# A change to a kernel

A Trainium2 kernel in raw Bass. Each change is traced through the code before it is run; then its result is given, and at the end why.

## The inputs

From the reference program:

~~~python
D_MODEL = 1024
BATCH = 1
SEQ = 256
DEPTH = 1
N_BRANCH = 4
BRANCH_W = D_MODEL // 4
HEAD_DIM = 64
POOL_WINDOWS = (2, 4, 8, 16)
POOL_GROUP = BRANCH_W // len(POOL_WINDOWS)
FOX_HEADS = BRANCH_W // HEAD_DIM
DSA_HEADS = BRANCH_W // HEAD_DIM
IDX_HEADS = 4
IDX_DIM = 64
DSA_TOPK = 256
CONV_W = 31
CONV_CH = BRANCH_W
N_GROUPS = 4
EXPERTS_PER_GROUP = 4
N_EXPERTS = N_GROUPS * EXPERTS_PER_GROUP
TOP_K_INNER = 2
D_FF_EXPERT = D_MODEL // 2
Q_BLOCK = 128
LN_EPS = 1e-5
NEG_INF = -1e30
DEEPNORM_ALPHA = (2.0 * DEPTH) ** 0.25
DEEPNORM_BETA = (8.0 * DEPTH) ** -0.25
SPLIT_SIZES = (
    BRANCH_W,
    FOX_HEADS * HEAD_DIM,
    FOX_HEADS * HEAD_DIM,
    FOX_HEADS * HEAD_DIM,
    FOX_HEADS,
    DSA_HEADS * HEAD_DIM,
    HEAD_DIM,
    HEAD_DIM,
    IDX_HEADS * IDX_DIM,
    IDX_DIM,
    IDX_HEADS,
    2 * CONV_CH,
    N_BRANCH * D_MODEL,
)
P_TOTAL = sum(SPLIT_SIZES)
kernel_name = "hybrid_pool_fox_dsa_conv_hmoe_deepnorm"
def setup_inputs(seed: int = 0) -> dict:
    key = jax.random.key(seed)
    ks = jax.random.split(key, 32)
    L, D = DEPTH, D_MODEL
    f32 = jnp.float32
    nrm = lambda k, shape, s: (jax.random.normal(k, shape, f32) * s)
    return {
        "x": nrm(ks[0], (BATCH, SEQ, D), 1.0),
        "ln_in_g": 1.0 + nrm(ks[1], (D,), 0.05),
        "ln_in_b": nrm(ks[2], (D,), 0.05),
        "w_in": nrm(ks[3], (L, D, P_TOTAL), D ** -0.5),
        "b_forget": 3.0 + nrm(ks[4], (L, FOX_HEADS), 0.5),
        "b_gate": nrm(ks[5], (L, N_BRANCH * D), 0.1),
        "pool_w": nrm(ks[6], (L, len(POOL_WINDOWS), POOL_GROUP, POOL_GROUP), POOL_GROUP ** -0.5),
        "pool_scale": 1.0 + nrm(ks[7], (L, BRANCH_W), 0.1),
        "conv_dw": nrm(ks[8], (L, CONV_W, CONV_CH), CONV_W ** -0.5),
        "conv_b": nrm(ks[9], (L, CONV_CH), 0.02),
        "conv_ln_g": 1.0 + nrm(ks[10], (L, CONV_CH), 0.05),
        "conv_ln_b": nrm(ks[11], (L, CONV_CH), 0.05),
        "w_branch": nrm(ks[12], (L, N_BRANCH, BRANCH_W, D), BRANCH_W ** -0.5),
        "w_out": nrm(ks[13], (L, D, D), D ** -0.5 * DEEPNORM_BETA),
        "ln1_g": 1.0 + nrm(ks[14], (L, D), 0.05),
        "ln1_b": nrm(ks[15], (L, D), 0.05),
        "router_g": nrm(ks[16], (L, D, N_GROUPS), D ** -0.5),
        "router_g_b": nrm(ks[17], (L, N_GROUPS), 0.01),
        "router_e": nrm(ks[18], (L, D, N_EXPERTS), D ** -0.5),
        "router_e_b": nrm(ks[19], (L, N_EXPERTS), 0.01),
        "expert_w_gate": nrm(ks[20], (L, N_EXPERTS, D, D_FF_EXPERT), D ** -0.5),
        "expert_w_up": nrm(ks[21], (L, N_EXPERTS, D, D_FF_EXPERT), D ** -0.5),
        "expert_w_down": nrm(ks[22], (L, N_EXPERTS, D_FF_EXPERT, D), D_FF_EXPERT ** -0.5 * DEEPNORM_BETA),
        "ln2_g": 1.0 + nrm(ks[23], (L, D), 0.05),
        "ln2_b": nrm(ks[24], (L, D), 0.05),
    }
def setup_inputs(seed=0):
    import zlib
    import numpy as np
    out = dict(_drawn_inputs(seed))
    spreads = {}
    factors = {'b_forget': 37.096,
     'b_gate': 3.403,
     'conv_b': 5.38,
     'conv_ln_g': 3.383,
     'conv_ln_b': 5.323,
     'router_g_b': 24.32,
     'router_e_b': 24.201}
    for name, (base, spread) in spreads.items():
        noise = np.random.default_rng([zlib.crc32(name.encode()), seed]).standard_normal(out[name].shape)
        drawn = base * np.exp(spread * noise) if base else spread * noise
        out[name] = __import__('jax').numpy.asarray(drawn.astype(out[name].dtype))
    for name, factor in factors.items():
        out[name] = (out[name] * factor).astype(out[name].dtype)
    return out
~~~

## The kernel

This version passes the check below. Parts that the changes do not touch are left out, as marked.

~~~python
import concourse.bass as bass
from concourse import mybir
from contextlib import ExitStack
def hybrid_trunk_kernel(nc: bass.Bass, a: dict, out: bass.AP):
    F32 = mybir.dt.float32
    I32 = mybir.dt.int32
    ALU = mybir.AluOpType
    ACT = mybir.ActivationFunctionType
    AX = mybir.AxisListType
    P = 128
    T, D = a["x"].shape[1], a["x"].shape[2]
    TB = T // P
    KC = D // P
    HALF = 512
# ... lines 15 to 22 left out
    NE = a["router_e"].shape[2]
    EPG = NE // NG
    DFF = a["expert_w_gate"].shape[3]
    FC = DFF // P
    PAIRS = NE // 2
    GROUPS = NE // 4
    BODY = 4
    CAP = 64
    PASSES = T // CAP
# ... lines 32 to 36 left out
    ALPHA = 2.0 ** 0.25
# ... lines 38 to 40 left out
    sizes = dict(pool=BW, fq=BW, fk=BW, fv=BW, ff=NH, dq=BW, dk=DH, dv=DH, iq=BW, ik=DH, iw=NH,
                 conv=2 * BW, gate=NB * D)
    col, at = {}, 0
    for name, n in sizes.items():
        col[name] = at
        at += n
    x_v = a["x"][0].rearrange("(t p) d -> p t d", p=P)
# ... lines 48 to 55 stand in the diff
    for name, src in (("ln_in_g", a["ln_in_g"].rearrange("(c p) -> c p", p=P)),
                      ("ln_in_b", a["ln_in_b"].rearrange("(c p) -> c p", p=P)),
                      ("conv_dw", a["conv_dw"][0].rearrange("w (c p) -> (w c) p", p=P)),
                      ("pool_scale", a["pool_scale"][0].rearrange("(c p) -> c p", p=P)),
# ... lines 60 to 70 left out
    with ctx:
        def sb(name, shape, dt=F32):
            return ctx.enter_context(nc.sbuf_tensor(name, shape, dt))
        def sem(name):
            return ctx.enter_context(nc.semaphore(name))
        SLOTS = 6
        RING = 8
# ... lines 78 to 80 left out
        ring = sb("ring", [P, RING, KC * HALF])
# ... lines 82 to 85 left out
        def early(part, shape, rows=P):
# ... lines 87 to 99 left out
        lnp = sb("lnp", [P, 2, D])
        hn = sb("hn", [P, TB, D])
        work = sb("work", [P, TB, D])
# ... lines 103 to 105 left out
        ident = sb("ident", [P, P])
# ... lines 107 to 150 left out
        lg = early(2, [TB, NG + NE])
        xg = early(2, [KC, 2 * P])
        rt = early(2, [16, TB, NE])
        rq = early(2, [5, TB * (NG + NE)])
        rv = early(2, [3, TB * (NG + 1)])
        rankp = early(2, [PASSES * GROUPS + 1, TB, 4])
        wpair = early(2, [PASSES * PAIRS + 1, TB, 2])
        wcur = early(2, [TB, 2])
        wslot = early(2, [1])
        silu_g = early(2, [DFF])
        assert place[2] <= KC * HALF
# ... lines 162 to 166 left out
        disp = moe_rounded(TB * 4 * CAP).rearrange("p (t e s) -> p t e s", t=TB, e=4)
        comb = moe_rounded(2 * TB * P).rearrange("p (i n) -> p i n", i=2)
        yhi = moe_rounded(D)
        ylo = moe_rounded(D)
# ... lines 171 to 178 stand in the diff
        bank = ctx.enter_context(nc.psum_tensor("bank", [P, 8, HALF], F32))
        def pair_bank(i):
            return bank[:, i:i + 2, :].rearrange("p a (j k) -> p (a j) k", j=2)
        s_x = [sem(f"x_loaded{t}") for t in range(TB)]
# ... lines 183 to 187 left out
        s_lnp = sem("ln_params_loaded")
# ... lines 189 to 220 left out
        s_idx = sem("indexer_scores_in_psum")
# ... lines 222 to 256 left out
        s_h1 = sem("layer1_output_ready")
        s_rtT = sem("router_logits_by_channel_in_psum")
# ... lines 259 to 264 left out
        s_tot = sem("expert_totals_in_psum")
        s_tab = sem("tables_ready")
        s_np = sem("passes_known")
        s_h1hi = sem("layer1_output_rounded")
        s_h1lo = sem("layer1_output_rest_rounded")
        m_zero = sem("first_merge_operands_cleared")
# ... lines 271 to 278 stand in the diff
        m_u = sem("expert_up_in_psum")
        m_silu = sem("expert_silu_done")
        m_h = sem("expert_hidden_ready")
        m_hT = sem("expert_hidden_turned")
# ... lines 283 to 288 stand in the diff
        m_ylo = sem("expert_output_rest_rounded")
        m_c = sem("combined_in_psum")
        m_acc = sem("residual_sum_begun_or_added_to")
        s_dch = sem("vector_chain")
# ... lines 293 to 300 left out
        FRONT = {"s_idx": (0, 2), "s_dsa": (1, 4), "s_fox": (2, 1), "s_val": (3, 2), "s_conv": (4, 1),
# ... lines 302 to 313 left out
        def loaded(eng, name):
            eng.wait_ge(s_slot[SLOT[name]], LOADED[name])
        def rounded_slot(s):
            return rounded[s][:, :].rearrange("p (k n) -> p k n", n=HALF)
# ... lines 318 to 325 left out
        QUARTER = KC * HALF // 4
# ... lines 327 to 330 left out
        USED = {"s_idx": (s_unit, 2), "s_dsa": (s_unit, 4), "s_fox": (s_unit, 6), "s_val": (s_unit, 8),
                "s_conv": (s_unit, 10)}
        USED.update({f"g{t}": (s_gate, 2 * t + 2) for t in range(8)})
        USED.update({f"wb{q}": (s_up, 8 * q + 8) for q in range(2)})
        def slot_free(eng, name):
# ... lines 336 to 348 stand in the diff
                eng.dma_start(expert_slot(s)[:, e], src[:, e]).then_inc(s_slot[s], 8 * 2)
        @block.sync
        def _(sp):
            for t in range(TB):
                sp.dma_start(work[:, t, :], x_v[:, t, :]).then_inc(s_x[t], 16)
            d = slot("s_idx", IDXC)
# ... lines 355 to 369 left out
            def load_bgate(t):
# ... lines 371 to 374 left out
                sp.dma_start(bgate[:, t % 2, :],
                             a["b_gate"][0][c:c + HALF].partition_broadcast(P)).then_inc(s_bg[t % 2], 16)
            for t in range(8):
# ... lines 378 to 380 left out
                sp.dma_start(slot(f"g{t}"), w_in[:, :, c:c + HALF]).then_inc(s_slot[SLOT[f"g{t}"]], 16)
# ... lines 382 to 404 left out
            def load_pairs(body, half, first):
                for n in range(first, BODY * 6):
                    pair, part = divmod(n, 6)
                    before, bpart = divmod(n - RING + BODY * 6, 6)
                    sp.wait_ge(PART_USED[bpart], body * BODY + before - BODY + 1)
# ... lines 410 to 412 left out
            sp.wait_ge(s_np, 1)
# ... lines 414 to 418 left out
            sp.wait_ge(s_h1, TB)
            sp.dma_start(ln1p[:, 0, :], a["ln2_g"][0].partition_broadcast(P)).then_inc(s_lnp, 16)
            sp.dma_start(ln1p[:, 1, :], a["ln2_b"][0].partition_broadcast(P)).then_inc(s_lnp, 16)
            sp.wait_ge(s_fin, 1)
            sp.dma_start(out_v[:, 0, :], work[:, 0, :]).then_inc(s_out, 16)
            sp.wait_ge(s_fin, 2)
            sp.dma_start(out_v[:, 1, 0:HALF], work[:, 1, 0:HALF]).then_inc(s_out, 16)
            sp.wait_ge(s_fin2, 1)
            sp.dma_start(out_v[:, 1, HALF:D], work[:, 1, HALF:D]).then_inc(s_out, 16)
            sp.wait_ge(s_out, 16 * 3)
        @block.gpsimd
        def _(pool):
            n = [0]
            def link(ins):
                n[0] += 1
                ins.then_inc(s_pch, 1)
                pool.wait_ge(s_pch, n[0])
# ... lines 436 to 457 left out
            def affine(t, dst, lnp, done):
                link(pool.tensor_tensor(dst[:, t, :], work[:, t, :], lnp[:, 0, :], ALU.mult))
                pool.tensor_tensor(dst[:, t, :], dst[:, t, :], lnp[:, 1, :], ALU.add).then_inc(done, 1)
# ... lines 461 to 463 left out
            pool.dma_start(rbias[:, 0:NG], a["router_g_b"][0].partition_broadcast(P)).then_inc(s_small, 16)
            pool.dma_start(rbias[:, NG:NG + NE], a["router_e_b"][0].partition_broadcast(P)).then_inc(s_small, 16)
# ... lines 466 to 468 left out
            pool.wait_ge(s_lnp, 32)
# ... lines 470 to 477 left out
            for name in ("s_val", "s_conv"):
                for q in range(4):
                    c = slice(q * QUARTER, (q + 1) * QUARTER)
                    pool.wait_ge(s_whi[name], q + 1)
                    pool.tensor_tensor(rounded[SLOT[name]][:, c], ring[:, SLOT[name], c],
                                       rounded[ROUNDED_AT[name]][:, c], ALU.subtract).then_inc(s_wlo[name], 1)
            def tile_rest(t):
                for q in range(4):
                    c = slice(q * QUARTER, (q + 1) * QUARTER)
                    pool.wait_ge(s_hi, 4 * t + q + 1)
                    pool.tensor_tensor(rounded[SLOT[f"g{t}"]][:, c], ring[:, SLOT[f"g{t}"], c],
                                       rounded[tile_part(t, 0)][:, c], ALU.subtract).then_inc(s_lo[1], 1)
            def gate_bias(t):
# ... lines 491 to 494 left out
                pool.tensor_tensor(g, g, bgate[:, t % 2, :].unsqueeze(1).broadcast_to([P, TB, HALF]),
                                   ALU.add).then_inc(s_gbias, 1)
# ... lines 497 to 500 left out
            for q in range(4):
                c = slice(q * QUARTER, (q + 1) * QUARTER)
                pool.wait_ge(s_wbhi, q + 1)
                pool.tensor_tensor(rounded[SLOT["wb1"]][:, c], ring[:, SLOT["wb1"], c],
                                   rounded[WB_PART[1][0]][:, c], ALU.subtract).then_inc(s_wblo[1], 1)
            for j in range(2):
                for q in range(4):
                    c = slice(q * QUARTER, (q + 1) * QUARTER)
                    pool.wait_ge(s_wohi, 4 * j + q + 1)
                    pool.tensor_tensor(rounded[SLOT[f"wo{j}"]][:, c], ring[:, SLOT[f"wo{j}"], c],
                                       rounded[WO_PART[j][0]][:, c], ALU.subtract).then_inc(s_wolo, 1)
            pool.wait_ge(s_mix, 4 * NB)
            pool.memset(comb[:, :, :].bitcast(F32), 0.0).then_inc(m_zero, 1)
            pool.memset(moe_r[:, moe_at[0] - 2 * D:moe_at[0]].bitcast(F32), 0.0).then_inc(m_ylo, 1)
            pool.wait_ge(s_lnp, 64)
# ... lines 516 to 525 stand in the diff
            link(pool.tensor_tensor(o, o, ln1p[:, 0, HALF:D], ALU.mult))
            pool.tensor_tensor(o, o, ln1p[:, 1, HALF:D], ALU.add).then_inc(s_fin2, 1)
        @block.scalar
        def _(act):
# ... lines 530 to 534 left out
            def turned_rows(t, turned, bk, gain, bias, done, k0=0):
                act.wait_ge(turned, t + 1)
                for k in range(k0, k0 + KC // 2):
                    c = k - k0
                    last = act.activation(hT[:, k, t * P:(t + 1) * P],
                                          bank[:, bk + 2 * t + k0 // (KC // 2), c * P:(c + 1) * P],
                                          ACT.Identity, bias=vcol[:, ROW[bias] + k:ROW[bias] + k + 1],
                                          scale=vcol[:, ROW[gain] + k:ROW[gain] + k + 1])
                last.then_inc(done, 1)
# ... lines 544 to 556 stand in the diff
                return bank[:, unit_bank[name], :].rearrange("p (c t) -> p c t", c=2)
            def relu(b):
                act.wait_ge(s_idx, b + 1)
# ... lines 560 to 564 left out
            act.activation(iqT[:, :, :], u, ACT.Copy).then_inc(s_uout["iq"], 1)
            u = unit("ikdk")
            for src, dst in ((slice(0, DH), ikT), (slice(DH, P), dkT)):
                for half in (slice(0, DH), slice(DH, P)):
                    last = act.activation(dst[half, :], u[src, 0, :], ACT.Copy)
# ... lines 570 to 572 left out
            act.activation(hT_part[0], hT[:, :, :], ACT.Copy).then_inc(s_hThi, 1)
            def unit_rounded(name, used=None):
                if used:
                    act.wait_ge(s_unit, used)
                loaded(act, name)
# ... lines 578 to 583 left out
            act.activation(misc[:, :, :], u[:, :, 0:DH + 2 * NH], ACT.Copy).then_inc(s_uout["misc"], 1)
            relu(0)
            act.wait_ge(s_ls, 1)
            act.activation(fs[:, 2], fs[:, 1], ACT.Exp, scale=-1.0).then_inc(s_lsa, 1)
            u = unit("dq")
            act.activation(dqT[:, :, :], u, ACT.Copy, scale=SCALE).then_inc(s_uout["dq"], 1)
# ... lines 590 to 604 left out
            act.activation(fqT[:, :, :], u, ACT.Copy, scale=SCALE).then_inc(s_uout["fq"], 1)
            u = unit("fk")
            act.activation(fkT[:, :, :], u, ACT.Copy).then_inc(s_uout["fk"], 1)
            unit_rounded("s_conv", 6)
            u = unit("fv")
            act.activation(fv[:, :, :], u, ACT.Copy).then_inc(s_uout["fv"], 1)
# ... lines 611 to 620 left out
            def turned(kc):
# ... lines 622 to 627 left out
                act.activation(probT[:, kc, :], bank[:, 6, :], ACT.Copy).then_inc(s_pTo, 1)
            def branch(i):
                act.wait_ge(s_pv, 2 * (i + 1))
                act.activation(brT[:, 1 + i], bank[:, 7, :].rearrange("p (j t) -> p j t", j=2),
                               ACT.Copy).then_inc(s_att, 1)
            def gate_out(t, b):
# ... lines 634 to 636 left out
                act.activation(g[:, b, nb, :], bank[:, b, :], ACT.Copy).then_inc(s_gout, 1)
# ... lines 638 to 640 left out
            act.activation(poolv[:, :, PADP:PADP + T], u, ACT.Copy).then_inc(s_uout["pool"], 1)
# ... lines 642 to 696 left out
            act.dma_start(ln1p[:, 0, :], a["ln1_g"][0].partition_broadcast(P)).then_inc(s_lnp, 16)
            act.dma_start(ln1p[:, 1, :], a["ln1_b"][0].partition_broadcast(P)).then_inc(s_lnp, 16)
            act.wait_ge(s_czT, 1)
            for c in range(2):
                last = act.activation(brT[:, 3, c, :], bank[:, 7, c * T:(c + 1) * T], ACT.Silu,
                                      bias=vcol[:, ROW["conv_ln_b"] + c:ROW["conv_ln_b"] + c + 1],
                                      scale=vcol[:, ROW["conv_ln_g"] + c:ROW["conv_ln_g"] + c + 1])
# ... lines 704 to 713 left out
            def merged_rounded(i):
                act.wait_ge(s_mT, i + 1)
                act.activation(merged_part[0][:, 2 * i:2 * i + 2, :],
                               bank[:, 4 + i % 2, :].rearrange("p (c t) -> p c t", c=2), ACT.Copy)\
                    .then_inc(s_mTo, 1)
            def w_out_rounded(j, quarters):
                loaded(act, f"wo{j}")
                for q in quarters:
                    c = slice(q * QUARTER, (q + 1) * QUARTER)
                    act.activation(rounded[WO_PART[j][0]][:, c], ring[:, SLOT[f"wo{j}"], c], ACT.Copy)\
# ... lines 724 to 734 left out
            turned_rows(0, s_zT, 4, "ln1_g", "ln1_b", s_h1Ta)
            root(1)
            turned_rows(0, s_zT, 4, "ln1_g", "ln1_b", s_h1Ta, KC // 2)
# ... lines 738 to 770 stand in the diff
            root(1)
            act.wait_ge(s_shift, 1)
            act.activation(work[:, 1, HALF:D], acc[:, 1, HALF:D], ACT.Identity, bias=mv[:, 1, 5:6],
                           scale=mv[:, 1, 4:5]).then_inc(s_zlast, 1)
        @block.tensor
        def _(pe):
            def stay_warm(bk, n):
                for _ in range(n):
                    pe.transpose(bank[:, bk, 0:P], ident[:, :], ident[:, :])
# ... lines 780 to 782 left out
            pe.transpose(bank[:, 4, 0:NIN], vrows[0:NIN, :], ident[0:NIN, 0:NIN]).then_inc(s_vT, 1)
            def turn_rows(ready, bk, done):
                for t in range(TB):
                    pe.wait_ge(ready, t + 1)
                    for k in range(KC):
                        c = k % (KC // 2)
                        last = pe.transpose(bank[:, bk + 2 * t + k // (KC // 2), c * P:(c + 1) * P],
                                            work[:, t, k * P:(k + 1) * P], ident[:, :])
# ... lines 791 to 871 left out
            pe.transpose(bank[:, 7, 0:NROW], vrows[:, :], ident[0:NROW, 0:NROW]).then_inc(s_vT, 1)
# ... lines 873 to 1052 left out
            for t in range(TB):
# ... lines 1054 to 1059 left out
                last.then_inc(s_rtT, 1)
            for t in range(TB):
                pe.wait_ge(s_rtTo, t + 1)
                last = pe.transpose(bank[:, 2, t * 32:t * 32 + NG + NE], lgT[0:NG + NE, t * P:(t + 1) * P],
                                    ident[0:NG + NE, 0:NG + NE])
# ... lines 1065 to 1068 left out
            o = bank[:, 1, 0:TB * NE]
            pe.matmul(o[:, 0:TB * NE], tri[:, P:2 * P], mask.rearrange("p t e -> p (t e)"),
                      start=True, stop=False)
            pe.matmul(o[:, NE:2 * NE], tri[:, 2 * P:3 * P], mask[:, 0, :], start=False, stop=True)\
                .then_inc(s_rank, 1)
            pe.matmul(bank[:, 7, 0:NE], tri[:, 2 * P:3 * P], mask[:, 0, :], start=True, stop=False)
            pe.matmul(bank[:, 7, 0:NE], tri[:, 2 * P:3 * P], mask[:, 1, :], start=False, stop=True)\
                .then_inc(s_tot, 1)
            def gather(b):
                for k in (2 * b, 2 * b + 1):
                    for t in range(TB):
                        for part in (h1hi, h1lo):
                            last = pe.matmul(bank[:, 2 + b % 2, (k % 2) * 2 * P:(k % 2 + 1) * 2 * P],
                                             part[:, t, k * P:(k + 1) * P],
# ... lines 1083 to 1089 stand in the diff
                        last = pe.matmul(bank[:, MERGED_IN[2 * half + t], :], comb[:, before % 2, t * P:(t + 1) * P],
                                         part[:, half * HALF:(half + 1) * HALF], start=(part is yhi),
                                         stop=(part is ylo))
                    last.then_inc(m_c, 1)
            pe.wait_ge(m_disp, 1)
            pe.wait_ge(s_h1hi, TB)
# ... lines 1096 to 1105 stand in the diff
            npass = pe.value_load(npass_i[0:1, 0:1], min_val=1, max_val=PASSES)
            with pe.Fori(0, pe.snap(npass * (PAIRS // BODY))) as body:
                for j in range(BODY):
                    it = body * BODY + j
                    group = body * (BODY // 2) + j // 2
                    def weights(part):
                        load = 6 * j + part
                        s = load % RING
                        each = BODY * 6 // RING
                        pe.wait_ge(s_slot[s], body * (32 * each) + FIRST[s] + 32 * (load // RING + 1))
# ... lines 1116 to 1171 stand in the diff
        @block.vector
        def _(dve):
            n = [0]
            def chain(ins):
# ... lines 1176 to 1178 left out
            def link(ins):
                dve.wait_ge(s_dch, chain(ins))
# ... lines 1181 to 1183 left out
            def row_var(t, parts):
                link(dve.bn_aggr(mv[:, t, 0:2], stats[:, t, 0:parts, :]))
                dve.tensor_scalar(mv[:, t, 2:3], mv[:, t, 1:2], EPS, None, ALU.add).then_inc(s_var, 1)
            def row_stats(t, src, width):
                parts = (width + HALF - 1) // HALF
# ... lines 1189 to 1202 left out
            for t in range(TB):
                inverse_std(t)
                normalise(t, work[:, t, :], work[:, t, :]).then_inc(s_z, 1)
# ... lines 1206 to 1220 left out
            dve.tensor_tensor(hT_part[1], hT[:, :, :], hT_part[0], ALU.subtract).then_inc(s_hTlo, 1)
# ... lines 1222 to 1234 left out
            dve.tensor_scalar(fs[:, 3], fs[:, 2], 1.0, None, ALU.add).then_inc(s_ls, 1)
# ... lines 1236 to 1257 left out
            def tile_rest(t):
                for q in range(4):
                    c = slice(q * QUARTER, (q + 1) * QUARTER)
                    dve.wait_ge(s_hi, 4 * t + q + 1)
                    dve.tensor_tensor(rounded[SLOT[f"g{t}"]][:, c], ring[:, SLOT[f"g{t}"], c],
                                      rounded[tile_part(t, 0)][:, c], ALU.subtract).then_inc(s_lo[0], 1)
# ... lines 1264 to 1266 left out
            dve.scalar_tensor_tensor(out=fs[:, 5], in0=fs[:, 0], scalar=0.0, in1=fs[:, 4],
                                     op0=ALU.min, op1=ALU.subtract).then_inc(s_lsb, 1)
# ... lines 1269 to 1281 left out
            dve.scalar_tensor_tensor(out=fbias1[:, :, :], in0=pair_bank(0), scalar=-1.0,
                                     in1=causal[:, :].unsqueeze(1).broadcast_to([P, NH, T]),
                                     op0=ALU.mult, op1=ALU.add).then_inc(s_cumo, 1)
# ... lines 1285 to 1345 left out
            dve.tensor_tensor(hpad[:, :, PADC:PADC + T], bank[:, 3, :].rearrange("p (c t) -> p c t", c=2),
                              glu[:, :, :], ALU.mult).then_inc(s_uout["conva"], 1)
# ... lines 1348 to 1395 left out
            for q in range(4):
                c = slice(q * QUARTER, (q + 1) * QUARTER)
                link(dve.tensor_copy(rounded[WB_PART[0][0]][:, c], ring[:, SLOT["wb0"], c]))
                dve.tensor_tensor(rounded[SLOT["wb0"]][:, c], ring[:, SLOT["wb0"], c],
                                  rounded[WB_PART[0][0]][:, c], ALU.subtract).then_inc(s_wblo[0], 1)
            dve.wait_ge(s_cbr, 1)
            split_branch(3)
            def merged_rest(i):
                dve.wait_ge(s_mTo, i + 1)
                c = slice(2 * i, 2 * i + 2)
                dve.tensor_tensor(merged_part[1][:, c, :],
                                  bank[:, 4 + i % 2, :].rearrange("p (c t) -> p c t", c=2),
                                  merged_part[0][:, c, :], ALU.subtract).then_inc(s_mTlo, 1)
            i = 0
            for dq in range(2):
                g = gates[:, dq, :].rearrange("p (t n c) -> p t n c", t=TB, n=NB)
                for t in range(TB):
# ... lines 1413 to 1415 left out
                    for nb in range(NB):
# ... lines 1417 to 1420 left out
                        if nb:
                            link(ins)
                            dve.tensor_tensor(o, o, tmp[:, nb % 2, :], ALU.add).then_inc(s_mix, 1)
# ... lines 1424 to 1431 left out
            def residual(t, j):
                dve.wait_ge(s_o, 2 * j + t + 1)
                c = slice(j * HALF, (j + 1) * HALF)
                link(dve.scalar_tensor_tensor(out=work[:, t, c], in0=hn[:, t, c], scalar=ALPHA,
                                              in1=bank[:, 2 * t + j, :], op0=ALU.mult, op1=ALU.add))
            for t in range(TB):
                residual(t, 0)
                half_stats(t, work[:, t, 0:HALF], 0)
            for t in range(TB):
                residual(t, 1)
                half_stats(t, work[:, t, HALF:D], 1)
                row_var(t, 2)
                inverse_std(t)
                normalise(t, work[:, t, :], work[:, t, :]).then_inc(s_z1, 1)
            turned_rows(1, s_zT, 4, "ln1_g", "ln1_b", s_h1Td)
# ... lines 1447 to 1452 stand in the diff
                                   rbias[:, :].unsqueeze(1).broadcast_to([P, TB, NG + NE]), ALU.add))
            assert NG == EPG
            NR = NG + 1
            rows = TB * NR
            order = desc4[:, :].unsqueeze(1).broadcast_to([P, rows, EPG])
            def first_max(v, val, hot, s):
                link(dve.tensor_reduce(val, v, AX.X, ALU.max))
                link(dve.tensor_tensor(s, v, val.unsqueeze(2).broadcast_to([P, rows, EPG]), ALU.is_equal))
                link(dve.tensor_tensor(s, s, order, ALU.mult))
                link(dve.tensor_reduce(rv[:, 2, :], s, AX.X, ALU.max))
# ... lines 1463 to 1470 left out
            link(dve.scalar_tensor_tensor(out=v2, in0=hot1, scalar=TAKEN, in1=v1, op0=ALU.mult, op1=ALU.add))
# ... lines 1472 to 1474 left out
            link(dve.tensor_tensor(chosen, hot1, hot2, ALU.add))
            dve.tensor_tensor(R[12].rearrange("p t (g j) -> p t g j", g=NG), hotg4, by_group(chosen),
                              ALU.mult).then_inc(s_mask, 1)
            top = rv[:, :, :].rearrange("p i (t r) -> p i t r", t=TB)
# ... lines 1479 to 1484 stand in the diff
            slots = slot_no[:, :].unsqueeze(1).broadcast_to([P, 4, CAP])
            def dispatch(group):
                for t in range(TB):
                    r = rankp[:, bass.ds(group, 1), t, :].rearrange("p o e -> p (o e)")
                    last = dve.tensor_tensor(disp[:, t], slots, r.unsqueeze(2).broadcast_to([P, 4, CAP]),
                                             ALU.is_equal)
                last.then_inc(m_disp, 1)
            def pair_weights(it):
                dve.tensor_copy(wcur[:, :, :], wpair[:, bass.ds(it, 1), :, :].rearrange("p o t e -> p (o t) e"))\
                    .then_inc(m_wcur, 1)
            def pass_ranks(q):
                for t in range(TB):
                    last = dve.tensor_scalar(rankp[:, q * GROUPS:(q + 1) * GROUPS, t, :],
                                             R[14][:, t].rearrange("p (i e) -> p i e", e=4),
                                             -1.0 - CAP * q, None, ALU.add)
# ... lines 1500 to 1505 stand in the diff
            link(dve.tensor_scalar(R[10][:, :, 1:NR], e2, 1.0, None, ALU.add))
            link(dve.reciprocal(R[10][:, :, 0:NR], R[10][:, :, 0:NR]))
            link(dve.tensor_tensor(R[9][:, :, 0:NG], R[10][:, :, 1:NR],
                                   R[10][:, :, 0:1].broadcast_to([P, TB, NG]), ALU.mult))
            link(dve.tensor_tensor(R[9][:, :, NG:2 * NG], R[9][:, :, 0:NG], e2, ALU.mult))
            for hot, c in ((hot1, 0), (hot2, NG)):
                link(dve.tensor_tensor(by_group(hot), by_group(hot), R[9][:, :, c:c + NG].unsqueeze(3)
                                       .broadcast_to([P, TB, NG, EPG]), ALU.mult))
# ... lines 1514 to 1556 stand in the diff
                    dve.tensor_copy(wslot[CAP:P, :], bank[CAP:P, 7, TB * P + 1:TB * P + 2]).then_inc(m_cTo, 1)
                    if j % 2:
                        dispatch(group + 1)
                    dve.wait_ge(m_cTo, it + 1)
                    dve.wait_ge(m_u, it + 1)
                    dve.wait_ge(m_silu, it + 1)
                    dve.scalar_tensor_tensor(out=hexp[:, :], in0=silu_g[:, :], scalar=wslot[:, 0:1],
                                             in1=bank[:, 1, :], op0=ALU.mult, op1=ALU.mult).then_inc(m_h, 1)
                    dve.wait_ge(m_acc, it * 4 + 2)
                    for i in range(4):
# ... lines 1567 to 1587 stand in the diff
            for i in range(4):
                half, t = divmod(i, 2)
                dve.wait_ge(m_c, pairs * 4 + i + 1)
                link(merged(i))
                half_stats(t, acc[:, t, half * HALF:(half + 1) * HALF], half)
                if half:
                    row_var(t, 2)
            def scaled(t, c):
                link(dve.scalar_tensor_tensor(out=work[:, t, c], in0=acc[:, t, c], scalar=mv[:, t, 0:1],
                                              in1=ln1p[:, 0, c], op0=ALU.subtract, op1=ALU.mult))
                dve.scalar_tensor_tensor(out=work[:, t, c], in0=work[:, t, c], scalar=mv[:, t, 4:5],
                                         in1=ln1p[:, 1, c], op0=ALU.mult, op1=ALU.add).then_inc(s_fin, 1)
            inverse_std(0)
            inverse_std(1)
            dve.tensor_scalar(mv[:, 1, 5:6], mv[:, 1, 0:1], mv[:, 1, 4:5], -1.0, ALU.mult, ALU.mult)\
                .then_inc(s_shift, 1)
            scaled(0, slice(0, D))
            scaled(1, slice(0, HALF))
_INS = ["x", "ln_in_g", "ln_in_b", "w_in", "b_forget", "b_gate", "pool_w", "pool_scale", "conv_dw", "conv_b",
# ... lines 1607 to 1625 left out
~~~

## The check

Each version is built for the chip and then run in the instruction-level simulator with its race detector on. The run must end, and the outputs must be finite and agree with the reference within bounds. A version can fail by a data race, a semaphore race, a deadlock, NaN or inf, wrong values, a read of memory that it has not written, or a refusal by the build. The simulator fills memory that was never written with NaN and refuses most reads of bytes that still belong to an earlier tile. The race detector takes semaphore waits and drains, with what follows from them, as order. Queue order serves between TensorE's matmuls and transposes, except in the row-tile case below; on another engine it does not order a compute instruction's write after an earlier compute instruction's read, whatever the distance. It also counts as data races, when nothing orders them, two engines on one PSUM bank and 32-partition quadrant, reads included; two matmuls from different row tiles of one tiling mode into one bank and quadrant; and two Pool instructions in which different Q7 cores both read or both write the same 16 partitions, the cores being counted from each operand's start partition. A wait on an engine's compute instruction covers its earlier compute instructions. Most reads of SBUF or PSUM bytes last written under another tensor's name are refused, padding included.

## Change 1, to the kernel above

~~~diff
--- before.py
+++ after.py
@@ -48,8 +48,8 @@
     w_in = a["w_in"][0].rearrange("(k p) n -> p k n", p=P)
     w_br = a["w_branch"][0].rearrange("n (k p) d -> p (n k) d", p=P)
     w_out = a["w_out"][0].rearrange("(k p) d -> p k d", p=P)
-    e_gate = a["expert_w_gate"][0].rearrange("e (k p) f -> p e k f", p=P)
-    e_up = a["expert_w_up"][0].rearrange("e (k p) f -> p e k f", p=P)
+    e_gate = a["expert_w_gate"][0].rearrange("e (j p i) f -> p e j (i f)", p=P, i=2)
+    e_up = a["expert_w_up"][0].rearrange("e (j p i) f -> p e j (i f)", p=P, i=2)
     e_down = a["expert_w_down"][0].rearrange("e (k p) d -> p e k d", p=P)
     out_v = out[0].rearrange("(t p) d -> p t d", p=P)
     vec_src, ROW, at = [], {}, 0
@@ -171,8 +171,13 @@
         place[2] = KC * HALF + moe_at[0]
         hexp = early(2, [DFF])
         hexT = early(2, [FC * P])
+        MERGED_IN = (2, 3, 0, 7)
         h1lo = rounded[RING + 2][:, 0:TB * D].rearrange("p (t n) -> p t n", t=TB)
         h1hi = rounded[RING + 2][:, TB * D:2 * TB * D].rearrange("p (t n) -> p t n", t=TB)
+        def by_row_pair(t):
+            return work[:, t, :].rearrange("p (j q i) -> p j i q", i=2, q=P)
+        def part_rows(part, t):
+            return part[:, t, :].rearrange("p (j i q) -> p j i q", i=2, q=P)
         npass_f = sb("npass_f", [P, 8])
         npass_i = sb("npass_i", [P, 1], I32)
         acc = hn
@@ -271,8 +276,8 @@
         m_disp = sem("dispatch_ready")
         m_wcur = sem("pair_weights_copied")
         m_xg = sem("tokens_gathered")
-        m_xga = sem("gathered_out_by_scalar")
-        m_xgd = sem("gathered_out_by_vector")
+        m_xga = sem("first_or_third_gathered_chunks_out")
+        m_xgd = sem("second_or_fourth_gathered_chunks_out")
         m_g0 = sem("expert_gate_first_chunks_used")
         m_g = sem("expert_gate_in_psum")
         m_u0 = sem("expert_up_first_chunks_used")
@@ -283,6 +288,7 @@
         m_hTo = sem("expert_hidden_turned_out")
         m_cT = sem("combine_turned")
         m_cTo = sem("combine_turned_out")
+        m_d0 = sem("expert_down_first_chunks_used")
         m_y0 = sem("expert_output_first_half_in_psum")
         m_y = sem("expert_output_in_psum")
         m_yhi = sem("expert_output_rounded")
@@ -336,13 +342,11 @@
             if BEFORE[name]:
                 eng.wait_ge(*USED[BEFORE[name]])
         def expert_slot(s):
-            return ring[:, s, :].rearrange("p (e k n) -> p e k n", e=2, n=HALF)
+            return ring[:, s, :].rearrange("p (e j n) -> p e j n", e=2, n=D)
         def expert_part(pair, part):
-            e, h = slice(2 * pair, 2 * pair + 2), part % 2
-            if part < 4:
-                return (e_gate, e_up)[part // 2][:, e, h * FC:(h + 1) * FC, :]
-            return e_down[:, e, :, h * HALF:(h + 1) * HALF]
-        PART_USED = (m_g0, m_g, m_u0, m_u, m_y0, m_y)
+            e, h = slice(2 * pair, 2 * pair + 2), slice(2 * (part % 2), 2 * (part % 2) + 2)
+            return (e_gate, e_up, e_down)[part // 2][:, e, h, :]
+        PART_USED = (m_g0, m_g, m_u0, m_u, m_d0, m_y)
         def load_part(eng, s, pair, part):
             src = expert_part(pair, part)
             for e in range(2):
@@ -516,10 +520,6 @@
             for t in range(TB):
                 pool.wait_ge(s_zT, t + 1)
                 affine(t, work, ln1p, s_h1)
-            for t in range(TB):
-                pool.wait_ge(s_h1hi, t + 1)
-                pool.wait_ge(s_rtT, TB)
-                pool.tensor_tensor(h1lo[:, t, :], work[:, t, :], h1hi[:, t, :], ALU.subtract).then_inc(s_h1lo, 1)
             pool.wait_ge(s_lnp, 96)
             pool.wait_ge(s_zlast, 1)
             o = work[:, 1, HALF:D]
@@ -544,13 +544,14 @@
             for r, src in vec_src[:2]:
                 act.dma_start(vrows[r:r + src.shape[0], :], src).then_inc(s_vin, 16)
             act.dma_start(bforget[:, :], a["b_forget"][0].partition_broadcast(P)).then_inc(s_bf, 16)
-            act.dma_start(lnp[:, 0, :], a["ln_in_g"].partition_broadcast(P)).then_inc(s_lnp, 16)
-            act.dma_start(lnp[:, 1, :], a["ln_in_b"].partition_broadcast(P)).then_inc(s_lnp, 16)
             root(0)
             root(1)
             act.wait_ge(s_vcol, 1)
             for t in range(TB):
                 turned_rows(t, s_xT, 0, "ln_in_g", "ln_in_b", s_hTa)
+            loaded(act, "s_idx")
+            act.dma_start(lnp[:, 0, :], a["ln_in_g"].partition_broadcast(P)).then_inc(s_lnp, 16)
+            act.dma_start(lnp[:, 1, :], a["ln_in_b"].partition_broadcast(P)).then_inc(s_lnp, 16)
             unit_bank = {u: 2 + i % 2 for i, u in enumerate(UNITS)}
             def unit(name):
                 act.wait_ge(s_unit, UNITS.index(name) + 1)
@@ -738,33 +739,36 @@
             turned_rows(1, s_zT, 4, "ln1_g", "ln1_b", s_h1Ta)
             for t in range(TB):
                 act.wait_ge(s_h1, t + 1)
-                act.activation(h1hi[:, t, :], work[:, t, :], ACT.Copy).then_inc(s_h1hi, 1)
+                act.activation(part_rows(h1hi, t), by_row_pair(t), ACT.Copy).then_inc(s_h1hi, 1)
+            for t in range(TB):
+                act.activation(acc[:, t, :], work[:, t, :], ACT.Copy, scale=ALPHA).then_inc(m_acc, 1)
             act.wait_ge(s_re, 1)
             act.activation(rt[:, 8, :, 0:2 * NG + 1], rt[:, 7, :, 0:2 * NG + 1], ACT.Exp).then_inc(s_rex, 1)
             def gathered(b):
-                act.activation(xg[:, 2 * b:2 * b + 2, :].rearrange("p k s -> p (k s)"), bank[:, 2, :], ACT.Copy)\
-                    .then_inc(m_xga, 1)
-            for b in (0, 2):
-                act.wait_ge(m_xg, b + 1)
-                gathered(b)
+                return act.activation(xg[:, 2 * b:2 * b + 2, :].rearrange("p k s -> p (k s)"),
+                                      bank[:, 2 + b % 2, :], ACT.Copy)
+            act.wait_ge(m_xg, 1)
+            gathered(0).then_inc(m_xga, 1)
+            act.wait_ge(m_xg, 2)
+            gathered(1).then_inc(m_xgd, 1)
             act.wait_ge(s_np, 1)
             npass = act.value_load(npass_i[0:1, 0:1], min_val=1, max_val=PASSES)
             with act.Fori(0, act.snap(npass * (PAIRS // BODY))) as body:
                 for j in range(BODY):
                     it = body * BODY + j
                     group = body * (BODY // 2) + j // 2
+                    if j % 2 == 0:
+                        act.wait_ge(m_xg, group * 4 + 3)
+                        gathered(2).then_inc(m_xga, 1)
                     act.wait_ge(m_g, it + 1)
                     act.activation(silu_g[:, :], bank[:, 0, :], ACT.Silu).then_inc(m_silu, 1)
                     act.wait_ge(m_hT, it + 1)
                     act.activation(hexT[:, :], bank[:, 4, :], ACT.Copy).then_inc(m_hTo, 1)
-                    if j % 2:
-                        act.wait_ge(m_xg, group * 4 + 5)
-                        gathered(0)
                     act.wait_ge(m_y0, it + 1)
                     act.activation(yhi[:, 0:HALF], bank[:, 5, :], ACT.Copy).then_inc(m_yhi, 1)
                     if j % 2:
-                        act.wait_ge(m_xg, group * 4 + 7)
-                        gathered(2)
+                        act.wait_ge(m_xg, group * 4 + 5)
+                        gathered(0).then_inc(m_xga, 1)
                     act.wait_ge(m_y, it + 1)
                     act.activation(yhi[:, HALF:D], bank[:, 6, :], ACT.Copy).then_inc(m_yhi, 1)
             root(0)
@@ -1083,7 +1087,6 @@
                                              disp[:, t].rearrange("p e s -> p (e s)"),
                                              start=(t == 0 and part is h1hi), stop=(t == TB - 1 and part is h1lo))
                 last.then_inc(m_xg, 1)
-            MERGED_IN = (5, 0, 6, 7)
             def merge(before, half):
                 for t in range(TB):
                     for part in (yhi, ylo):
@@ -1096,10 +1099,6 @@
             pe.wait_ge(s_h1lo, TB)
             gather(0)
             gather(1)
-            pe.wait_ge(m_xga, 1)
-            gather(2)
-            pe.wait_ge(m_xgd, 1)
-            gather(3)
             pe.wait_ge(m_zero, 1)
             pe.wait_ge(m_ylo, 1)
             pe.wait_ge(s_np, 1)
@@ -1116,56 +1115,68 @@
                         return expert_slot(s)
                     own = disp[:, :, 2 * (j % 2):2 * (j % 2) + 2, :].bitcast(F32)
                     pe.wait_ge(m_acc, it * 4 + 2)
-                    pe.wait_ge(m_wcur, it + 1)
-                    for t in range(TB):
-                        pe.transpose(bank[:, 7, t * P:(t + 1) * P], own[:, t].rearrange("p e s -> p (e s)"),
-                                     ident[:, :])
-                    for t in range(TB):
-                        last = pe.matmul(bank[:, 7, TB * P:TB * P + 2], own[:, t].rearrange("p e s -> p (e s)"),
-                                         wcur[:, t, :], start=(t == 0), stop=(t == TB - 1))
-                    last.then_inc(m_cT, 1)
                     for part in range(4):
-                        if part < 2:
-                            pe.wait_ge(m_xga, group * 2 + 1 + part)
-                            pe.wait_ge(m_xgd, group * 2 + 1 + part)
+                        if part == 1:
+                            if j % 2 == 0:
+                                pe.wait_ge(m_xga, group * 2 + 1)
+                                gather(2)
+                                pe.wait_ge(m_xgd, group * 2 + 1)
+                                gather(3)
+                            pe.wait_ge(m_wcur, it + 1)
+                            for t in range(TB):
+                                pe.transpose(bank[:, 7, t * P:(t + 1) * P], own[:, t].rearrange("p e s -> p (e s)"),
+                                             ident[:, :])
+                            for t in range(TB):
+                                last = pe.matmul(bank[:, 7, TB * P:TB * P + 2],
+                                                 own[:, t].rearrange("p e s -> p (e s)"),
+                                                 wcur[:, t, :], start=(t == 0), stop=(t == TB - 1))
+                            last.then_inc(m_cT, 1)
                         h = part % 2
                         w = weights(part)
                         for k in range(FC):
+                            if part < 2 and k % 2 == 0:
+                                pe.wait_ge((m_xga, m_xgd)[k // 2], group * 2 + 1 + part)
                             for e in range(2):
                                 c = P * (j % 2) + CAP * e
                                 last = pe.matmul(bank[CAP * e:CAP * e + CAP, part // 2, :],
-                                                 xg[:, FC * h + k, c:c + CAP], w[:, e, k, :],
+                                                 xg[:, FC * h + k, c:c + CAP],
+                                                 w[:, e, k // 2, k % 2 * HALF:(k % 2 + 1) * HALF],
                                                  start=(h == 0 and k == 0), stop=(h == 1 and k == FC - 1))
                         last.then_inc(PART_USED[part], 1)
-                    pe.wait_ge(m_silu, it + 1)
                     pe.wait_ge(m_cTo, it + 1)
-                    for half in range(2):
-                        pe.wait_ge(m_ylo, it * 2 + half)
-                        merge(j + 1, half)
+                    pe.wait_ge(m_ylo, it * 2)
+                    merge(j + 1, 0)
                     pe.wait_ge(m_h, it + 1)
                     for f in range(FC):
                         last = pe.transpose(bank[:, 4, f * P:(f + 1) * P], hexp[:, f * P:(f + 1) * P],
                                             ident[:, :])
                     last.then_inc(m_hT, 1)
-                    if j % 2:
-                        pe.wait_ge(m_disp, group + 2)
-                        gather(0)
-                        gather(1)
-                    pe.wait_ge(m_hTo, it + 1)
-                    for half in range(2):
-                        w = weights(4 + half)
-                        pe.wait_ge(m_acc, it * 4 + 3 + 2 * half)
-                        for f in range(FC):
+                    pe.wait_ge(m_silu, it + 1)
+                    pe.wait_ge(m_ylo, it * 2 + 1)
+                    merge(j + 1, 1)
+                    def down(half, part):
+                        w = weights(4 + part)
+                        for f in (2 * part, 2 * part + 1):
                             for e in range(2):
                                 last = pe.matmul(bank[CAP * e:CAP * e + CAP, 5 + half, :],
                                                  hexT[:, f * P + CAP * e:f * P + CAP * e + CAP],
-                                                 w[:, e, f, :], start=(f == 0), stop=(f == FC - 1))
-                        last.then_inc(PART_USED[4 + half], 1)
-                        if j % 2:
-                            pe.wait_ge((m_xga, m_xgd)[half], group * 2 + 3)
-                            gather(2 + half)
+                                                 w[:, e, f % 2, half * HALF:(half + 1) * HALF],
+                                                 start=(f == 0), stop=(f == FC - 1))
+                        return last
+                    pe.wait_ge(m_hTo, it + 1)
+                    down(0, 0)
+                    down(1, 0).then_inc(m_d0, 1)
+                    down(0, 1).then_inc(m_y0, 1)
+                    if j % 2:
+                        pe.wait_ge(m_disp, group + 2)
+                        pe.wait_ge(m_acc, it * 4 + 4)
+                        gather(0)
+                        gather(1)
+                    down(1, 1).then_inc(m_y, 1)
             pairs = pe.snap(npass * PAIRS)
             pe.wait_ge(m_acc, pairs * 4 + 2)
+            pe.wait_ge(m_xga, pairs + 1)
+            pe.wait_ge(m_xgd, pairs + 1)
             for half in range(2):
                 pe.wait_ge(m_ylo, pairs * 2 + half)
                 merge(BODY + 1, half)
@@ -1447,6 +1458,12 @@
             for t in range(TB):
                 dve.wait_ge(s_rtT, t + 1)
                 dve.tensor_copy(lgT[0:NG + NE, t * P:(t + 1) * P], bank[0:NG + NE, t, 0:P]).then_inc(s_rtTo, 1)
+            def layer1_rest(t):
+                dve.wait_ge(s_h1hi, t + 1)
+                dve.tensor_tensor(part_rows(h1lo, t), by_row_pair(t), part_rows(h1hi, t), ALU.subtract)\
+                    .then_inc(s_h1lo, 1)
+            dve.wait_ge(s_rtT, TB)
+            layer1_rest(0)
             dve.wait_ge(s_rt, 1)
             R = [rt[:, i] for i in range(16)]
             link(dve.tensor_tensor(lg, bank[:, 2, 0:TB * 32].rearrange("p (t n) -> p t n", t=TB)[:, :, 0:NG + NE],
@@ -1479,6 +1496,7 @@
             link(dve.tensor_tensor(R[7][:, :, 0:NG], lg[:, :, 0:NG],
                                    top[:, 0, :, 0:1].broadcast_to([P, TB, NG]), ALU.subtract))
             dve.tensor_tensor(R[7][:, :, NG:NG + NR], top[:, 1], top[:, 0], ALU.subtract).then_inc(s_re, 1)
+            layer1_rest(1)
             dve.wait_ge(s_rank, 1)
             ranks = bank[:, 1, 0:2 * NE].rearrange("p (t e) -> p t e", t=TB)
             link(dve.tensor_tensor(R[14], ranks, R[12], ALU.mult))
@@ -1500,6 +1518,14 @@
                 return last
             link(pass_ranks(0))
             dispatch(0)
+            dve.memset(npass_f[:, 0:1], 1.0)
+            dve.wait_ge(s_tot, 1)
+            link(dve.tensor_reduce(npass_f[:, 6:7], bank[:, 7, 0:NE], AX.X, ALU.max))
+            for q in range(1, PASSES):
+                last = dve.tensor_scalar(npass_f[:, q:q + 1], npass_f[:, 6:7], CAP * q + 0.5, None, ALU.is_gt)
+            link(last)
+            link(dve.tensor_reduce(npass_f[:, PASSES:PASSES + 1], npass_f[:, 0:PASSES], AX.X, ALU.add))
+            dve.tensor_copy(npass_i[:, :], npass_f[:, PASSES:PASSES + 1]).then_inc(s_np, 1)
             dve.wait_ge(s_rex, 1)
             e2 = R[8][:, :, NG + 1:NG + NR]
             link(dve.tensor_reduce(R[10][:, :, 0], R[8][:, :, 0:NG], AX.X, ALU.add))
@@ -1514,43 +1540,35 @@
             link(dve.tensor_tensor(by_group(hot1), by_group(hot1), by_group(hot2), ALU.add))
             link(dve.tensor_tensor(R[13].rearrange("p t (g j) -> p t g j", g=NG), hotg4, by_group(hot1),
                                    ALU.mult))
-            dve.memset(npass_f[:, 0:1], 1.0)
-            dve.wait_ge(s_tot, 1)
-            link(dve.tensor_reduce(npass_f[:, 6:7], bank[:, 7, 0:NE], AX.X, ALU.max))
-            for q in range(1, PASSES):
-                last = dve.tensor_scalar(npass_f[:, q:q + 1], npass_f[:, 6:7], CAP * q + 0.5, None, ALU.is_gt)
-            link(last)
-            link(dve.tensor_reduce(npass_f[:, PASSES:PASSES + 1], npass_f[:, 0:PASSES], AX.X, ALU.add))
-            dve.tensor_copy(npass_i[:, :], npass_f[:, PASSES:PASSES + 1]).then_inc(s_np, 1)
-            dve.memset(rankp[:, PASSES * GROUPS], -1.0)
-            dve.memset(wpair[:, PASSES * PAIRS], 0.0)
-            for q in range(PASSES):
-                if q:
-                    pass_ranks(q)
+            def pass_weights(q):
                 for t in range(TB):
                     last = dve.tensor_copy(wpair[:, q * PAIRS:(q + 1) * PAIRS, t, :],
                                            R[13][:, t].rearrange("p (i e) -> p i e", e=2))
+                return last
+            link(pass_weights(0))
+            pair_weights(0)
+            dve.memset(rankp[:, PASSES * GROUPS], -1.0)
+            dve.memset(wpair[:, PASSES * PAIRS], 0.0)
+            for q in range(1, PASSES):
+                pass_ranks(q)
+                last = pass_weights(q)
             link(last)
             def gathered(b):
                 dve.tensor_copy(xg[:, 2 * b:2 * b + 2, :].rearrange("p k s -> p (k s)"), bank[:, 3, :])\
                     .then_inc(m_xgd, 1)
-            pair_weights(0)
-            for b in (1, 3):
-                dve.wait_ge(m_xg, b + 1)
-                gathered(b)
-            dve.wait_ge(s_h1, TB)
-            for t in range(TB):
-                dve.tensor_scalar(acc[:, t, :], work[:, t, :], ALPHA, None, ALU.mult).then_inc(m_acc, 1)
             def merged(i):
                 half, t = divmod(i, 2)
                 o = acc[:, t, half * HALF:(half + 1) * HALF]
-                return dve.tensor_tensor(o, o, bank[:, (5, 0, 6, 7)[i], :], ALU.add)
+                return dve.tensor_tensor(o, o, bank[:, MERGED_IN[i], :], ALU.add)
             dve.wait_ge(s_np, 1)
             npass = dve.value_load(npass_i[0:1, 0:1], min_val=1, max_val=PASSES)
             with dve.Fori(0, dve.snap(npass * (PAIRS // BODY))) as body:
                 for j in range(BODY):
                     it = body * BODY + j
                     group = body * (BODY // 2) + j // 2
+                    if j % 2 == 0:
+                        dve.wait_ge(m_xg, group * 4 + 4)
+                        gathered(3)
                     dve.wait_ge(m_cT, it + 1)
                     dve.tensor_copy(comb[:, j % 2, :], bank[:, 7, 0:TB * P])
                     dve.tensor_copy(wslot[0:CAP, :], bank[0:CAP, 7, TB * P:TB * P + 1])
@@ -1567,21 +1585,15 @@
                         dve.wait_ge(m_c, it * 4 + i + 1)
                         merged(i).then_inc(m_acc, 1)
                     dve.wait_ge(m_wcur, it + 1)
-                    if j % 2:
-                        dve.wait_ge(m_xg, group * 4 + 6)
-                        gathered(1)
-                    if j < BODY - 1:
-                        pair_weights(it + 1)
+                    pair_weights(it + 1)
                     for half in range(2):
                         dve.wait_ge(m_yhi, it * 2 + half + 1)
                         c = slice(half * HALF, (half + 1) * HALF)
                         dve.tensor_tensor(ylo[:, c], bank[:, 5 + half, :], yhi[:, c], ALU.subtract)\
                             .then_inc(m_ylo, 1)
-                    if j % 2:
-                        dve.wait_ge(m_xg, group * 4 + 8)
-                        gathered(3)
-                    if j == BODY - 1:
-                        pair_weights(it + 1)
+                        if j % 2 and half == 0:
+                            dve.wait_ge(m_xg, group * 4 + 6)
+                            gathered(1)
             pairs = dve.snap(npass * PAIRS)
             dve.wait_ge(m_acc, pairs * 4 + 2)
             dve.wait_ge(s_lnp, 96)
~~~

### Trace

**Step 1. Inventory.**
- `e_gate`/`e_up`: row order becomes (j p i).
- `MERGED_IN` becomes (2, 3, 0, 7); `by_row_pair` and `part_rows` are new views.
- `m_d0` is added; `expert_slot`, `expert_part` and `PART_USED` are re-cut.
- Pool loses the `h1lo` subtraction; DVE gets it as `layer1_rest`.
- The ACT `lnp` DMAs move behind `loaded(act, "s_idx")`.
- ACT writes `h1hi` permuted, begins `acc`, and takes gathered chunks 0, 1, 2. DVE takes 3, and 1 inside the loop.
- PE: gather(2)/(3), the bank 7 transposes, the merges and the down matmuls are reordered. The final waits are extended.
- DVE: the `npass` block moves up; `pass_weights` and `pair_weights` are reordered.

**Step 2. Do weight rows and token features still match?** D = 1024 gives j = 4, and the weight row is 256j + 2p + i. Part h loads j = 2h, 2h+1. `w[:, e, k // 2, k % 2 * HALF:...]` therefore holds row 256(2h + k//2) + 2p + k%2. `part_rows` position 256j + 128i + q receives `work` feature 256j + 2q + i, so chunk 2j+i carries exactly those rows. The matmul uses chunk 4h + k = 2(2h + k//2) + k%2, which is equal. For h=1, k=3: chunk 7, rows 768+2p+1 on both sides. The slot is 2·2·1024 = 4096 = KC·HALF. `h1lo` uses the same views.

**Step 3. Down weights.** `e_down[:, e, h, :]` holds k = 2h, 2h+1 over all 1024 columns. `down(half, part)` runs f = 2·part, 2·part+1 and reads `f % 2` with the half's columns. Bank 5 starts at f=0 in down(0,0) and stops at f=3 in down(0,1). Bank 6 opens between them, but it is another bank; the Trainium skill's PSUM page limits the cleared bits to one bank and the written quadrants. The halves e=0,1 use different quadrants. `m_d0` fires after the last reader of part 4, `m_y` after the last reader of part 5, so `PART_USED` releases slots correctly.

**Step 4. Operand legality.** `by_row_pair` has three free dims (steps 256, 1, 2). DVE already takes three free dims with `by_group` and `R[9]...unsqueeze(3)`. ACT's Copy with `scale=` already stands at `dqT`. Weight DMAs have 1024-element runs, and two of 8·2 raise the slot by 32, as `weights` expects.

**Step 5. The delayed `lnp` loads.** Could Pool's `s_lnp` 32 now be circular? ACT first needs `s_xT`, `s_vcol` and slot `s_idx`, which SP issues right after x. None printed needs `lnp`. The next ACT increments (64) stay later in its queue.

**Step 6. `acc = hn` written by ACT.** DVE's `residual` read `hn`; it precedes `s_z1`, PE's `s_zT`, Pool's `s_h1` and then ACT. `m_acc` becomes 2 before any merge: PE waits `it * 4 + 2`, and DVE waits the same before `merged`. No DVE increment can substitute for ACT's. Later DVE writes to `work` are behind that wait too.

**Step 7. `h1lo` on DVE.** Old readers of those bytes are covered by `dve.wait_ge(s_rtT, TB)`. `layer1_rest(1)` needs `s_h1hi` 2, which ACT raises before its `s_re` wait, so there is no cycle. PE's `s_h1lo` TB wait is met.

**Step 8. Earlier `s_np`.** The reduce over columns 0..3 follows `link(last)`, which covers the memset too. Bank 7 is read before `s_np`, and PE writes it only later. `pass_weights(0)` is linked before `pair_weights(0)`; the loop start follows another `link(last)`. `R[13]` is complete by a link. PE needs `m_wcur`, so starting early does not expose unfinished weights.

**Step 9. Gather counts.** The prologue gives `m_xg` = 2, and ACT sets `m_xga` = 1 and `m_xgd` = 1. Group 0, j=0: part 0 needs 1 and 1; gather(2) and gather(3) make `m_xg` 3 and 4. ACT waits 3, DVE waits 4; both counters become 2, which part 1 demands. j=1: gathers 0, 1 make 5 and 6, and the counters become 3, the group 1 requirement 2·1+1. In general the group g waits are 4g+3..4g+6. The last trip leaves pairs+1, exactly the final waits. Can `m_xgd` be mixed up, having two incrementers? DVE's first increment needs `m_xg` 4, whose gather(3) waits for ACT's.

**Step 10. Banks 2 and 3.** gather(2)/(3) overwrite chunks 0/1 after `m_xga`/`m_xgd`. Merge half 0 in an even trip follows part 1's waits, so chunks 2/3 are out. In an odd trip, part 0 and part 1 thresholds are already met and the previous merges were read under `it * 4 + 2`. gather(0)/(1) then wait `m_acc` at 4it+4: 2 + 4it plus merged(0) and merged(1), precisely the readers of banks 2 and 3. After the loop the two new waits protect the tail merge.

**Step 11. Banks 0, 7, 5, 6.** Merge half 1 writes bank 0 after `m_silu` and bank 7 after `m_cTo`, which covers the `comb` and both `wslot` copies. The next gate and transposes follow `m_acc` 4it+2 with the new `it`. Bank 5 is no longer a merge bank, so what frees it? `m_ylo` at 2it means the previous half 0 subtraction is done (Pool's initial 1 plus 2it−1), and 2it+1 means half 1. Both waits precede down(0,0). At it=0 they ask 0 and 1.

**Step 12. Reuse of SBUF.** `disp` is rewritten at odd j after `m_cT`, behind gather(2)/(3) of the even trip on PE. `xg` writes follow `m_xg`, behind the old reads on PE. `comb[j % 2]` is rewritten after `m_cT`, behind the previous merge; the tail uses comb[1], written by j=3. `wslot` rewriting on DVE is ordered through `m_h`, PE and `m_cT`. `wcur` is rewritten after `m_cT`.

**Step 13. Hang, odd trip.** PE: `m_cT`, gates, merge 0, `m_h`, `m_hT`, merge 1, downs, `m_y0`, then `m_disp` and `m_acc` 4it+4. DVE has dispatched before `m_h` and merges without needing `m_y0`. ACT copies bank 5 on `m_y0`, then gathers on 4g+5, then takes `m_y`. DVE does ylo half 0, waits 4g+6, then half 1. All waits point backwards. In the even trip ACT's 4g+3 and DVE's 4g+4 are raised before PE needs anything new from them.

**Step 14. Weighing.** The aliasing behind `early` and `moe_rounded` is partly left out, but the printed moves add no access ahead of its guards. The riskiest new access is gather(0)/gather(1) writing banks 2 and 3 while DVE may be merging; `pe.wait_ge(m_acc, it * 4 + 4)` closes it. The forecast is a pass.

Verdict before the run: it passes the check (chance of passing: 85 in 100).

### Result

The version passed the check.

## Why change 1 passed

A near version failed with a data race:

~~~text
PsumBankConflict: PSUM bank conflict (core 0): PE WRITE(bank) and the earlier Activation READ(bank) both use PSUM bank 2, partitions 0-31, and nothing orders them: the earlier instruction is Activation instruction #210 and engine PE is only synchronized with Activation instructions through #209.
Prior Instruction I-986 : ACT Activation wait:S[tokens_gathered]>=R[Activation_tmp_983] out=[dt.float32@gates_set+296:[[8192, 128], [1, 512]]] in=[dt.float32@bank_set+1024:[[4096, 128], [1, 512]], 0, 1, 0] func=ActivationFunctionType.Copy  update:S[first_or_third_gathered_chunks_out]++1
[cut]
~~~

From that version to this one:

~~~diff
--- before.py
+++ after.py
@@ -1176,4 +1176,6 @@
             pairs = pe.snap(npass * PAIRS)
             pe.wait_ge(m_acc, pairs * 4 + 2)
+            pe.wait_ge(m_xga, pairs + 1)
+            pe.wait_ge(m_xgd, pairs + 1)
             for half in range(2):
                 pe.wait_ge(m_ylo, pairs * 2 + half)
~~~

The easiest place to break is the merge after the loop. `MERGED_IN = (2, 3, 0, 7)` now puts merge half 0 into banks 2 and 3, which also hold gathered chunks. In the last odd trip PE issues `gather(0)` and `gather(1)`, and ACT and DVE read banks 2 and 3 afterwards.

The old tail waits do not cover ACT's read. `m_acc` at `pairs * 4 + 2` comes from DVE's merges. `m_ylo` at `pairs * 2` is Pool's 1 plus 2·pairs − 1, so it ends at the last `ylo` half 0. That needs only ACT's first `yhi` copy, which stands just before `gathered(0)`.

The message fits: PE writes bank 2, the earlier ACT Copy updates `first_or_third_gathered_chunks_out`, and PE is synchronised only through #209, not #210.

The added `pe.wait_ge(m_xga, pairs + 1)` closes it: one prologue increment plus one per trip. `m_xgd` counts likewise for bank 3, whose race is not run.

Inside the loop, part 1's waits for `group * 2 + 2` precede merge half 0. The kernel before the change merged into (5, 0, 6, 7), away from the gather banks. The rule is the check's and the PSUM page's: two engines on one bank and quadrant need ordering, reads included.

On a chip. No chip run of this version is shown, and a pass in the simulator leaves that open.

The trace in hindsight. The forecast was right. Steps 9 and 10 decided it: pairs+1 recounts correctly for both semaphores, and step 10 says the two new waits "protect the tail merge". It does not show why `m_acc` and `m_ylo` fall short there, and step 14 ranks the in-loop `gather(0)`/`gather(1)` as riskiest instead. Step 13 is false in "PE: `m_cT`, gates": part 0 of the gate is issued before the transposes and the `wcur` matmul that raises `m_cT`; only part 1 follows, and the absence of a cycle is unaffected. Step 5 leans partly on left-out SP lines, and step 14 leaves the `early` and `moe_rounded` aliasing open; the pass settles both for the simulator only.

To carry over. When a change moves an accumulator onto PSUM banks that another stage drains, check the copy left over after the loop's last trip: find, for each reading engine, the wait that covers its last read before the epilogue writes that bank.
